# A change to a kernel

A Trainium2 kernel in raw Bass. Each change is traced through the code before it is run; then its result is given, and at the end why.

## The inputs

From the reference program:

~~~python
D_MODEL = 1024
BATCH = 1
SEQ = 256
DEPTH = 2
HEAD_DIM = 64
ROT_DIM = HEAD_DIM // 4
ROPE_THETA = 500000.0
A_HEADS = D_MODEL // HEAD_DIM
A_KV_HEADS = 4
A_GROUP = A_HEADS // A_KV_HEADS
CMP_BLOCK = 32
CMP_STRIDE = 16
CMP_HID = 256
SLC_BLOCK = 64
N_SEL = 16
NSA_WIN = 512
Q_BLOCK = 128
A_Q = A_HEADS * HEAD_DIM
A_KV = A_KV_HEADS * HEAD_DIM
A_SPLITS = tuple(A_Q + i * A_KV for i in range(7))
A_IN = A_Q + 6 * A_KV + 3 * A_HEADS
B_HEADS = D_MODEL // HEAD_DIM
B_KV_HEADS = 2
B_GROUP = B_HEADS // B_KV_HEADS
SWA_WIN = 128
SWA_BLOCK = 128
B_Q = B_HEADS * HEAD_DIM
B_KV = B_KV_HEADS * HEAD_DIM
D_FF = 2816
N_EXPERTS = 8
TOP_K = 2
D_FF_EXPERT = 3584
MOE_BLOCK = 128
N_A_LAYERS = DEPTH // 2
N_B_LAYERS = DEPTH - N_A_LAYERS
N_DENSE = (DEPTH + 1) // 2
N_MOE = DEPTH // 2
ALPHA = (2 * DEPTH) ** 0.25
BETA = (8 * DEPTH) ** -0.25
LN_EPS = 1e-5
NEG = -1e30
FORCE = 1e9
kernel_name = "yoco_nsa_swa_sink_moe_deepnorm"
_drawn_inputs = setup_inputs
def setup_inputs(seed: int = 0) -> dict:
    key = jax.random.key(seed)
    ks = jax.random.split(key, 20)
    f32 = jnp.float32
    nrm = lambda k, shape, s: jax.random.normal(k, shape, f32) * s
    return {
        "x": nrm(ks[0], (BATCH, SEQ, D_MODEL), 1.0),
        "positions": jnp.arange(SEQ, dtype=jnp.int32)[None, :] + jax.random.randint(ks[1], (BATCH, 1), 0, 4096, dtype=jnp.int32),
        "w_in_a": nrm(ks[2], (N_A_LAYERS, D_MODEL, A_IN), D_MODEL ** -0.5),
        "w_out_a": nrm(ks[3], (N_A_LAYERS, A_Q, D_MODEL), BETA * A_Q ** -0.5),
        "cmp_pos": nrm(ks[4], (N_A_LAYERS, 2, CMP_BLOCK, HEAD_DIM), 0.1),
        "cmp_w1": nrm(ks[5], (N_A_LAYERS, 2, CMP_BLOCK * HEAD_DIM, CMP_HID), (CMP_BLOCK * HEAD_DIM) ** -0.5),
        "cmp_w2": nrm(ks[6], (N_A_LAYERS, 2, CMP_HID, HEAD_DIM), CMP_HID ** -0.5),
        "w_kv_shared": nrm(ks[7], (D_MODEL, 2 * B_KV), D_MODEL ** -0.5),
        "w_q_b": nrm(ks[8], (N_B_LAYERS, D_MODEL, B_Q), D_MODEL ** -0.5),
        "w_out_b": nrm(ks[9], (N_B_LAYERS, B_Q, D_MODEL), BETA * B_Q ** -0.5),
        "sinks_b": nrm(ks[10], (N_B_LAYERS, B_HEADS), 0.5),
        "ln_g": 1.0 + nrm(ks[11], (DEPTH, 2, D_MODEL), 0.02),
        "ln_b": nrm(ks[12], (DEPTH, 2, D_MODEL), 0.02),
        "dense_w_in": nrm(ks[13], (N_DENSE, D_MODEL, 2 * D_FF), D_MODEL ** -0.5),
        "dense_w_out": nrm(ks[14], (N_DENSE, D_FF, D_MODEL), BETA * D_FF ** -0.5),
        "moe_router": nrm(ks[15], (N_MOE, D_MODEL, N_EXPERTS), D_MODEL ** -0.5),
        "moe_w_in": nrm(ks[16], (N_MOE, N_EXPERTS, D_MODEL, 2 * D_FF_EXPERT), D_MODEL ** -0.5),
        "moe_w_out": nrm(ks[17], (N_MOE, N_EXPERTS, D_FF_EXPERT, D_MODEL), BETA * D_FF_EXPERT ** -0.5),
    }
def setup_inputs(seed=0):
    import zlib
    import numpy as np
    out = dict(_drawn_inputs(seed))
    spreads = {}
    factors = {'cmp_pos': 3.519, 'sinks_b': 8.0}
    for name, (base, spread) in spreads.items():
        noise = np.random.default_rng([zlib.crc32(name.encode()), seed]).standard_normal(out[name].shape)
        drawn = base * np.exp(spread * noise) if base else spread * noise
        out[name] = __import__('jax').numpy.asarray(drawn.astype(out[name].dtype))
    for name, factor in factors.items():
        out[name] = (out[name] * factor).astype(out[name].dtype)
    return out
~~~

## The kernel

This version passes the check below. Parts that the changes do not touch are left out, as marked.

~~~python
from contextlib import ExitStack
import concourse.bass as bass
from concourse import mybir
from concourse.bass import ds
F32 = mybir.dt.float32
F32R = mybir.dt.float32r
BF16 = mybir.dt.bfloat16
I32 = mybir.dt.int32
ALU = mybir.AluOpType
ACT = mybir.ActivationFunctionType
X = mybir.AxisListType.X
P = 128
SEQ, D, HD = 256, 1024, 64
NT = SEQ // P
DC = D // P
ROT = HD // 4
ROPE_THETA = 500000.0
A_IN, A_KV = 2608, 256
CMP_STRIDE, CMP_HID = 16, 256
N_CMP = SEQ // CMP_STRIDE - 1
CMP_PAIRS = 16
FF, FFE, NE = 2816, 3584, 8
FT = FFE // 512
DEPTH = 2
ALPHA = float((2 * DEPTH) ** 0.25)
SCALE = HD ** -0.5
LN_EPS = 1e-5
NEG = -1e30
UNIT = 2048
RING = 7
SPLITS = 3
LAG, LAG_V = 4, 6
TWO_PI_PARTS = (6.28125, 1.9350051879882812e-03, 3.0199159819e-07)
def weight_items():
    items = [("in_a", c, k) for c in (2, 3, 4) for k in range(2)] + [("in_a", 5, 0)]
    items += [("in_a", 0, k) for k in range(2)]
    items += [("cmp", c, k) for c in range(2) for k in range(2)]
    items += [("in_a", 1, k) for k in range(2)]
    items += [("out_a", c, k) for k in range(2) for c in range(2)]
    items += [("dense_in", c, part) for c in range(FF // 256) for part in range(2)]
    items += [("dense_out", 0, k) for k in range(FF // 256)]
    items += [("q_b", 0, k) for k in range(2)] + [("kv", 0, 0)] + [("q_b", 1, k) for k in range(2)]
    items += [("out_b", c, k) for k in range(2) for c in range(2)]
    return items
ITEMS = weight_items()
N_FIRST = len(ITEMS)
AT = {}
for _n, (_kind, _, _) in enumerate(ITEMS):
    AT.setdefault(_kind, _n)
EXPERT = []
for _f in range(FT):
    EXPERT += [("g", _f, 0), ("g", _f, 1), ("u", _f, 0), ("u", _f, 1)]
    if _f >= 2:
        EXPERT += [("o", _f - 2, 0), ("o", _f - 2, 1)]
for _f in (FT - 2, FT - 1):
    EXPERT += [("o", _f, 0), ("o", _f, 1)]
PER_EXPERT = len(EXPERT)
SLOTS = RING + 4
_ORDER = [(N_FIRST + n) % RING for n in range(RING)] + list(range(RING, SLOTS))
_SHORT = -PER_EXPERT % SLOTS
_ROUNDS = -(-PER_EXPERT // SLOTS)
SLOT = [s for r in range(_ROUNDS) for s in _ORDER[:SLOTS - (r >= _ROUNDS - _SHORT)]]
assert len(SLOT) == PER_EXPERT and PER_EXPERT % SPLITS == 0
def last_in_slot(k):
    return next(j for j in range(k - 1, k - 1 - PER_EXPERT, -1) if SLOT[j % PER_EXPERT] == SLOT[k])
LAST_GU = [EXPERT.index(("u", f, 1)) for f in range(FT)]
TURN_AFTER = [LAST_GU[0] + 4, LAST_GU[1] + 4] + [LAST_GU[f] + 2 for f in range(2, FT)]
ROWS_AT = 16
EXPERT_WORK = {PER_EXPERT + SPLITS - 1: [("y", 0)]}
for _f in range(FT):
    EXPERT_WORK.setdefault(LAST_GU[_f] + SPLITS, []).append(("act", _f))
for _f in range(FT):
    EXPERT_WORK.setdefault(TURN_AFTER[_f] + SPLITS, []).append(("turn", _f))
EXPERT_WORK.setdefault(24, []).append(("build", 0))
EXPERT_WORK.setdefault(PER_EXPERT - 1, []).append(("rows", 0))
def attention_jobs(order, nbr):
    jobs = []
    for pb, tiles in enumerate(order):
        left = {tt: [(b, h0) for b in range(2) for h0 in range(0, 4, 512 // (nbr * P * (tt + 1)))] for tt in range(NT)}
        size = {tt: len(left[tt]) for tt in range(NT)}
        for t in tiles:
            if t in "xy":
                jobs.append(("cmp", 0, 0, "xy".index(t), 0, 16, 32, False, False))
                continue
            tt = int(t)
            b, h0 = left[tt].pop(0)
            jobs.append(("main", pb, b, tt, h0, 512 // (nbr * P * (tt + 1)), P * (tt + 1),
                         len(left[tt]) == size[tt] - 1, not left[tt]))
    return jobs
JOBS_A = attention_jobs(("101010111xy011", "001010111111"), 2)
JOBS_B = attention_jobs(("101101", "011011"), 1)
def mains(jobs, upto):
    return sum(1 for j in jobs[:upto] if j[0] == "main")
def by_pool(job):
    return job[0] == "main" and job[3] == 1
def pooled(jobs, upto):
    return sum(1 for j in jobs[:upto] if by_pool(j))
PROJ_A = [(k, n, tt, w) for n, (k, w) in enumerate(
    [("cmpkv", 512), ("slckv", 512), ("winkv", 512), ("gate", 48), ("q0", 512), ("q1", 512)]) for tt in range(NT)]
PROJ_B = [(k, n, tt, w) for n, (k, w) in enumerate([("qb0", 512), ("kv", 256), ("qb1", 512)]) for tt in range(NT)]
FIRST_A, LAST_A = [0, 2, 4, 6, 7, 13], [1, 3, 5, 6, 8, 14]
FIRST_B, LAST_B = [AT["q_b"] + n for n in (0, 2, 3)], [AT["q_b"] + n for n in (1, 2, 4)]
STAGED_A, LATE_A = (4, 6), (5, 7)
STAGED_B, LATE_B = (2, 3), (3, 4)
ROUND_A, SPLIT_A = (10, 16, len(JOBS_A) + 1), (12, 18, len(JOBS_A) + 2)
ROUND_B, SPLIT_B = (6, len(JOBS_B), len(JOBS_B) + 1), (8, len(JOBS_B) + 1, len(JOBS_B) + 2)
N_DENSE = FF // 256
TURNS = {"cmpkv": 2, "slckv": 1, "winkv": 1, "gate": 1, "q0": 2, "q1": 2, "kv": 1, "qb0": 1, "qb1": 1}
def decoder_kernel(nc, x, positions, w_in_a, w_out_a, cmp_pos, cmp_w1, cmp_w2, w_kv_shared, w_q_b, w_out_b,
                   sinks_b, ln_g, ln_b, dense_w_in, dense_w_out, moe_router, moe_w_in, moe_w_out, out):
    ctx = ExitStack()
    with ctx:
        def sb(name, shape, dt=F32):
            return ctx.enter_context(nc.sbuf_tensor(name, shape, dt))
        def sem(name):
            return ctx.enter_context(nc.semaphore(name))
# ... lines 117 to 166 left out
        there_i = sb("there_i", [P, 2, NT, 1], I32)
        there_g = sb("there_g", [P, 2, NT, 1])
        bound = sb("bound", [P, 1])
        base = [-(-nc.sbuf_base // 64) * 64]
        def place(*parts):
            size = 0
            found = []
            for name, shape, dt in parts:
                found.append(nc.alloc_sbuf_tensor_at(name, shape, dt, offset=base[0]))
                n = 4
                for x_ in shape[1:]:
                    n *= x_
                size = max(size, n)
            base[0] += size
            return found if len(found) > 1 else found[0]
# ... lines 182 to 185 left out
        pre, cmp_l = place(("pre", [P, NT, D], F32), ("cmp_l", [P, 2, CMP_PAIRS, 64], F32R))
# ... lines 187 to 189 left out
        arena, arena_r = place(("arena", [P, 12800], F32), ("arena_r", [P, 12800], F32R))
        def room(at, *shape, of=None):
            n = 1
            for x_ in shape:
                n *= x_
            v = (arena if of is None else of)[:, at:at + n]
            names = "abcd"[:len(shape)]
            if len(shape) > 1:
                v = v.rearrange(f"p ({' '.join(names)}) -> p {' '.join(names)}", **dict(zip(names[1:], shape[1:])))
            return v
# ... lines 200 to 213 left out
        pcT = [room(10752, 4, P), room(11264, 4, P)]
        ex = [room(8704 + 512 * k, 512) for k in range(LAG)] + [pre[:, 1, 512:D]]
        pT = pre[:, :, :].rearrange("p t d -> p (t d)")[:, 0:512 * (LAG_V - LAG + 1)]\
            .rearrange("p (k n) -> p k n", n=512)
        actTh = room(0, FF // P, SEQ, of=arena_r)
# ... lines 219 to 235 left out
        bank = [ctx.enter_context(nc.psum_tensor(f"bank{i}", [P, 512], F32)) for i in range(8)]
        landed = [sem(f"landed{i}") for i in range(SLOTS)]
        rounded = sem("rounded")
        split = sem("split")
# ... lines 240 to 290 left out
        gap_exp = sem("gap_exp")
        sel_ready = sem("sel_ready")
        ranked = sem("ranked")
        plan_ready = sem("plan_ready")
        e_pick = sem("e_pick")
        e_put = sem("e_put")
        e_silu = sem("e_silu")
        e_act = sem("e_act")
        e_turned = sem("e_turned")
        e_high = sem("e_high")
        e_low = sem("e_low")
        e_putT = sem("e_putT")
        e_putT_moved = sem("e_putT_moved")
        e_rows = sem("e_rows")
        e_rows_high = sem("e_rows_high")
        e_rows_low = sem("e_rows_low")
        e_y = sem("e_y")
        y_stored = sem("y_stored")
        there_ready = sem("there_ready")
        found = sem("found")
        summed_rows = sem("summed_rows")
        added = sem("added")
        rows_stored = sem("rows_stored")
        e_y_high = sem("e_y_high")
        e_y_low = sem("e_y_low")
        e_back = sem("e_back")
        e_added = sem("e_added")
        done = sem("done")
        zeros_ready = sem("zeros_ready")
        zero_filled = sem("zero_filled")
        rows_ready = sem("rows_ready")
        scattered = sem("scattered")
        xg_landed = sem("xg_landed")
        xb = nc.dram_tensor("xb", [(2 * NE + 1) * P, D], F32)
        xb_by_turn = xb.rearrange("(s p) n -> s p n", p=P)
        in_a = w_in_a[0].rearrange("(c p) n -> p c n", p=P)
        d_in = dense_w_in[0].rearrange("(c p) n -> p c n", p=P)
        d_out = dense_w_out[0].rearrange("(c p) n -> p c n", p=P)
        q_b = w_q_b[0].rearrange("(c p) (b a n) -> p c b a n", p=P, b=2, a=2)
        kv_w = w_kv_shared.rearrange("(c p) n -> p c n", p=P)
        e_in = moe_w_in[0].rearrange("e (c p) n -> e p c n", p=P)
        e_out = moe_w_out[0].rearrange("e (c p) n -> e p c n", p=P)
        out_a = w_out_a[0].rearrange("(a b r d) n -> b d a r n", a=2, b=2, r=4, d=HD)
        out_b = w_out_b[0].rearrange("(b r d) n -> b d r n", b=2, r=8, d=HD)
        def start_item(sp, n):
# ... lines 336 to 346 left out
            elif kind in ("out_a", "out_b"):
                for b in range(2):
                    dst = slot[b * HD:(b + 1) * HD, :].rearrange("p (r n) -> p r n", r=4)
                    cols = slice(512 * c, 512 * c + 512)
                    src = out_a[b, :, k, :, cols] if kind == "out_a" else out_b[b, :, 4 * k:4 * k + 4, cols]
                    sp.dma_start(dst, src).then_inc(sig, 16)
            elif kind == "dense_in":
# ... lines 354 to 363 left out
        def size_of(n):
            return DC * 48 if n < N_FIRST and ITEMS[n][:2] == ("in_a", 5) else UNIT
        BEFORE = [32 * sum(1 for n in range(N_FIRST) if n % RING == s) for s in range(RING)] + [0] * 4
        def out_bank(proj, j):
            if j >= len(proj) - NT:
                return 7 - j % NT
            if proj[j][0] == "gate":
                return 0
            return (j - len(proj) + (2 if proj is PROJ_A else 0)) % 4
        def score_bank(jobs, i):
            return bank[(i - len(jobs)) % 4]
        def slot_of(n):
            return slot_at[n % RING if n < N_FIRST else SLOT[n - N_FIRST]]
        def expert_landed(eng, i, k):
            s = SLOT[k % PER_EXPERT]
            nth = sum(1 for j in range(k + 1) if SLOT[j % PER_EXPERT] == s)
            eng.wait_ge(landed[s], BEFORE[s] + 16 * nth + 16 * SLOT.count(s) * i)
        def expert_used(eng, i, k):
            eng.wait_ge(used, N_FIRST + k + 1 + PER_EXPERT * i)
        def moved(eng, n):
            if n >= 0:
                mine = [m for m in range(n + 1) if MOVER[m] == MOVER[n]]
                eng.wait_ge(moved_v if MOVER[n] == "v" else moved_a, len(mine))
        T_X = 0
        T_A = T_X + 4
        first_a = [T_A + sum(TURNS[p[0]] for p in PROJ_A[:j]) for j in range(len(PROJ_A) - NT)]
        T_HID = first_a[-1] + TURNS["q0"]
        T_JA = T_HID + 1
        def number_turns(start, jobs, late, each):
            of_jobs, of_late = [], []
            for i in range(len(jobs) + LAG):
                if i >= LAG:
                    of_jobs.append(start)
                    start += 1
                if i in late:
                    of_late.append(start)
                    start += each
            return of_jobs, of_late, start
# ... lines 402 to 404 left out
        T_B = T_H2 + 4
        first_b = [T_B + sum(TURNS[p[0]] for p in PROJ_B[:j]) for j in range(len(PROJ_B) - NT)]
        T_JB = first_b[-1] + TURNS["kv"]
        job_b, late_b, T_H3 = number_turns(T_JB, JOBS_B, LATE_B, TURNS["qb1"])
        first_b += late_b
        T_END = T_H3 + 4
        def turns_of(proj, first, j):
            return range(first[j], first[j] + TURNS[proj[j][0]])
        MOVER = ["v" if n % 2 else "a" for n in range(T_END)]
        TBANK = [4 + n % 4 if n < first_a[8] else 4 + n % 2 for n in range(T_END)]
# ... lines 415 to 428 left out
        def _(sp):
            sp.wait_ge(x_landed, 16)
            for n in range(N_FIRST):
                if n >= RING:
                    sp.wait_ge(split, n - RING + 1)
                start_item(sp, n)
            def expert_item(i, k, expert, first=False):
                kind, f, half = EXPERT[k]
                s = SLOT[k]
                before = last_in_slot(k)
                if not first or before >= 0:
                    sp.wait_ge(split, N_FIRST + before + 1 + PER_EXPERT * i)
                elif s < RING:
                    sp.wait_ge(split, max(n for n in range(N_FIRST) if n % RING == s) + 1)
                elif s < RING + 2:
                    sp.wait_ge(heads_out, 8)
                else:
                    sp.wait_ge(routed, 1)
                if kind == "o":
                    src = e_out[ds(expert, 1), :, 4 * f + 2 * half:4 * f + 2 * half + 2, :]
                    dst = slot_at[s].rearrange("p (c n) -> p c n", c=2)
                else:
                    at = (kind == "u") * FFE + 512 * f
                    src = e_in[ds(expert, 1), :, 4 * half:4 * half + 4, at:at + 512]
                    dst = slot_at[s].rearrange("p (c n) -> p c n", c=4)
                sp.dma_start(dst, src.rearrange("e p c n -> (e p) c n")).then_inc(landed[s], 16)
            for k in range(PER_EXPERT):
                if k == ROWS_AT:
                    sp.wait_ge(scattered, 16 * 4)
                    sp.wait_ge(e_added, 1)
                    sp.wait_ge(e_rows, 2)
                    sp.dma_start(xg, xb_by_turn[1]).then_inc(xg_landed, 16)
                expert_item(0, k, 0, first=True)
            sp.sem_inc(y_stored, 1)
            sp.wait_ge(plan_ready, 1)
            last = sp.value_load(turns_i[0:1, 0:1], min_val=NE - 1, max_val=2 * NE - 1)
            def store_rows(i):
                sp.wait_ge(e_y, 2 * i)
                sp.dma_start(xb_by_turn[ds(i - 1, 1)].rearrange("e p n -> (e p) n"), ysb).then_inc(y_stored, 16)
            with sp.Fori(1, last) as i:
                for k in range(PER_EXPERT):
                    if k == ROWS_AT:
                        store_rows(i)
                        sp.wait_ge(e_rows, 2 * i + 2)
                        sp.dma_start(xg, xb_by_turn[ds(i + 1, 1)].rearrange("e p n -> (e p) n")).then_inc(xg_landed, 16)
                    expert_item(i, k, i % NE)
            for k in range(PER_EXPERT):
                if k == ROWS_AT:
                    store_rows(last)
                expert_item(last, k, NE - 1)
            for n in range(4):
                sp.wait_ge(h_ready, 12 + n + 1)
                tt, cols = n // 2, slice(512 * (n % 2), 512 * (n % 2) + 512)
                sp.dma_start(out[0, tt * P:tt * P + P, cols], h[:, tt, cols]).then_inc(done, 16)
            sp.wait_ge(done, 16 * 4)
        @block.gpsimd
        def _(pool):
            n = [0]
            def step(ins):
                n[0] += 1
                ins.then_inc(consts_step, 1)
                pool.wait_ge(consts_step, n[0])
            step(pool.memset(ident[:, :], 0.0))
            step(pool.affine_select(out=ident[:, :], in_=ident[:, :], compare_op=ALU.not_equal, fill=1.0, base=0,
                                    pattern=[[-1, P]], channel_multiplier=1))
            pool.sem_inc(ident_ready, 1)
            step(pool.tensor_copy(identb[:, :], ident[:, :]))
            pool.sem_inc(ident_ready, 1)
            for j in range(ROT // 2):
                step(pool.memset(freq[:, j:j + 1], float(ROPE_THETA ** (-2.0 * j / ROT))))
# ... lines 499 to 529 left out
            def copy_unturned(j):
                s = stage[:, j % 2, :].rearrange("p (a g d) -> p a g d", a=2, d=HD)
                pool.wait_ge(staged_a, j + 1)
                pool.tensor_copy(s[:, 1, :, ROT:], s[:, 0, :, ROT:]).then_inc(staged_p, 1)
            for tt in range(NT):
                copy_unturned(len(PROJ_A) - 2 * NT + tt)
            def normalize(jobs, before):
                for i, job in enumerate(jobs):
                    if jobs is JOBS_A and i in STAGED_A:
                        copy_unturned(len(PROJ_A) - NT + STAGED_A.index(i))
                    if by_pool(job):
                        w = job[6]
                        pool.wait_ge(weighed, before + pooled(jobs, i + 1))
                        for k in range(512 // w):
                            e = ex[i % (LAG + 1)][:, k * w:k * w + w]
                            ins = pool.tensor_scalar(e, e, rg[:, i % 8, k:k + 1], None, ALU.mult)
                        ins.then_inc(normed, 1)
            normalize(JOBS_A, 0)
            pool.wait_ge(h_ready, 4)
            pool.memset(zeros, 0.0).then_inc(zeros_ready, 1)
            pool.wait_ge(h_ready, 8)
            pool.memset(vpad, 0.0).then_inc(padded, 1)
            normalize(JOBS_B, pooled(JOBS_A, len(JOBS_A)))
            pool.wait_ge(h_ready, 12)
            pool.tensor_scalar(pre[:, :, :], h[:, :, :], ALPHA, None, ALU.mult).then_inc(e_added, 1)
            pool.wait_ge(zero_filled, 16 * 2)
            pool.wait_ge(rows_ready, 1)
            for tt in range(NT):
                for k in range(2):
                    pool.indirect_dma_start(xb[:, :], bass.IndirectOffsetOnAxis(ap=rows_i[:, k, tt, :], axis=0),
                                            h[:, tt, :], None).then_inc(scattered, 16)
            pool.wait_ge(there_ready, 1)
            last = pool.value_load(turns_i[0:1, 0:1], min_val=NE - 1, max_val=2 * NE - 1)
            pool.wait_ge(y_stored, 16 * last + 1)
            pool.wait_ge(e_rows, 2 * last + 2)
            pool.sem_inc(rows_stored, 1)
            for tt in range(NT):
                for k in range(2):
                    if tt:
                        pool.wait_ge(summed_rows, k + 1)
                    pool.indirect_dma_start(h[:, k, :], None, xb[:, :],
                                            bass.IndirectOffsetOnAxis(ap=there_i[:, k, tt, :], axis=0)).then_inc(found, 16)
                pool.wait_ge(found, 32 * (tt + 1))
                for k in range(2):
                    pool.tensor_scalar(h[:, k, :], h[:, k, :], there_g[:, k, tt, :], None, ALU.mult).then_inc(added, 1)
                    pool.wait_ge(added, 4 * tt + 2 * k + 1)
                    pool.tensor_tensor(pre[:, tt, :], pre[:, tt, :], h[:, k, :], ALU.add).then_inc(added, 1)
                    pool.wait_ge(added, 4 * tt + 2 * k + 2)
                    pool.sem_inc(summed_rows, 1)
        @block.scalar
        def _(act_e):
            act_e.dma_start(h[:, :, :], x[0].rearrange("(t p) d -> p t d", p=P)).then_inc(x_landed, 16)
            act_e.dma_start(pos_i[:, :], positions[0].rearrange("(t p) -> p t", p=P),
                            allow_slow_non_contiguous=True).then_inc(pos_landed, 16)
            act_e.dma_start(posr[:, :, :], cmp_pos[0].rearrange("v (j a) d -> j v (a d)", a=2)).then_inc(small_landed, 16)
            for kv in range(2):
                for twice in range(2):
                    act_e.dma_start(w2[:, kv, :, twice, :], cmp_w2[0, kv].rearrange("(c p) d -> p c d", p=P))\
                         .then_inc(small_landed, 16)
            act_e.dma_start(router[:, :, :], moe_router[0].rearrange("(c p) e -> p c e", p=P),
                            allow_slow_non_contiguous=True).then_inc(small_landed, 16)
            act_e.dma_start(sink[:, :], sinks_b[0:1, :].to_broadcast([P, 16])).then_inc(small_landed, 16)
            def load_norm(k):
                for part, src in enumerate((ln_g, ln_b)):
                    act_e.dma_start(lnp[:, part, :], src[k // 2, k % 2:k % 2 + 1, :].to_broadcast([P, D]))\
                         .then_inc(ln_landed, 16)
            n_round = [0]
            def split_weights(upto):
                for n in range(n_round[0], upto):
                    if n < N_FIRST:
                        act_e.wait_ge(landed[n % RING], 32 * (n // RING + 1))
                    else:
                        expert_landed(act_e, 0, n - N_FIRST)
                    if n >= SPLITS:
                        act_e.wait_ge(used, n - SPLITS + 1)
                    size = size_of(n)
                    act_e.activation(wh[:, n % SPLITS, 0:size], slot_of(n)[:, 0:size], ACT.Copy).then_inc(rounded, 1)
                n_round[0] = max(n_round[0], upto)
            def turn_h(first, tt):
                for q in range(2):
                    n = 2 * tt + q
                    act_e.wait_ge(turned, first + n + 1)
                    act_e.activation(hTh[:, 4 * q:4 * q + 4, tt * P:tt * P + P],
                                     bank[TBANK[first + n]][:, :].rearrange("p (c n) -> p c n", c=4), ACT.Copy)\
                         .then_inc(high, 1)
# ... lines 615 to 649 left out
            def take_turned(j, proj, first):
                for t, n in enumerate(turns_of(proj, first, j)):
                    if MOVER[n] == "a":
                        copy_projection(act_e, n, proj[j], t)
            def copy_projection(eng, n, p, t):
                kind, _, tt, _ = p
                eng.wait_ge(turned, n + 1)
                src = bank[TBANK[n]]
                cols = slice(tt * P, tt * P + P)
                if kind == "cmpkv":
                    act_e.activation(kcvT[0:64, t, :, cols], src[0:64, :].rearrange("p (g n) -> p g n", g=4), ACT.Copy)
                    lo = 1 if tt == 0 else 0
                    act_e.activation(kcvT[64:128, t, :, tt * P + lo - 1:tt * P + P - 1],
                                     src[64:128, :].rearrange("p (g n) -> p g n", g=4)[:, :, lo:], ACT.Copy)\
                         .then_inc(moved_a, 1)
                elif kind in ("slckv", "winkv"):
                    act_e.activation(kT[:, :, int(kind == "winkv"), cols],
                                     src[:, 0:256].rearrange("p (g n) -> p g n", g=2), ACT.Copy).then_inc(moved_a, 1)
                elif kind in ("q0", "q1"):
                    pb = int(kind[-1])
                    act_e.activation((qrT if t else qT)[:, 4 * pb:4 * pb + 4, cols],
                                     src[:, :].rearrange("p (g n) -> p g n", g=4), ACT.Copy, scale=SCALE)\
                         .then_inc(moved_a, 1)
                elif kind == "kv":
                    act_e.activation(kT[:, 0, 0, cols], src[:, 0:P], ACT.Copy).then_inc(moved_a, 1)
                else:
                    pb = int(kind[-1])
                    act_e.activation(qrT[:, 4 * pb:4 * pb + 4, cols],
                                     src[:, :].rearrange("p (g n) -> p g n", g=4), ACT.Copy, scale=SCALE)\
                         .then_inc(moved_a, 1)
            def projections(proj, base, first, last, upto):
                for m in range(upto):
                    split_weights(last[m] + SPLITS)
                    if m >= 1:
                        for tt in range(NT):
                            take_turned(NT * (m - 1) + tt, proj, first)
                    for tt in range(NT):
                        stage_part(NT * m + tt, proj, base, first, last)
                    if m == 1 and proj is PROJ_A:
                        act_e.wait_ge(cmp_sum, 1)
                        act_e.activation(cmp_h[:, :, :, :], cmp_in, ACT.Copy).then_inc(cmp_high, 1)
# ... lines 691 to 714 left out
            def along_b(i):
                for tt in range(NT):
                    if i == STAGED_B[tt]:
                        stage_part(len(PROJ_B) - NT + tt, PROJ_B, len(PROJ_A), first_b, LAST_B)
                    if i == LATE_B[tt]:
                        take_turned(len(PROJ_B) - NT + tt, PROJ_B, first_b)
# ... lines 721 to 757 left out
            def norm_part(k, first):
                for tt in range(NT):
                    act_e.wait_ge(var_ready, NT * k + tt + 1)
                    act_e.activation(std[:, tt, 0:1], std[:, tt, 1:2], ACT.Sqrt).then_inc(std_ready, 1)
                    if k < 3:
                        turn_h(first, tt)
                if k < 3:
                    load_norm(k + 1)
# ... lines 766 to 794 left out
            def split_expert(i, k):
                expert_landed(act_e, i, k)
                expert_used(act_e, i, k - SPLITS)
                n = N_FIRST + k
                act_e.activation(wh[:, n % SPLITS, :], slot_at[SLOT[k % PER_EXPERT]], ACT.Copy).then_inc(rounded, 1)
# ... lines 800 to 803 left out
            def take_rows(value):
                for q in range(2):
                    act_e.wait_ge(e_rows, 2 * value + q - 1)
                    act_e.activation(xgTh[:, 4 * q:4 * q + 4, :],
                                     bank[2 + q][:, :].rearrange("p (c n) -> p c n", c=4), ACT.Copy)\
                         .then_inc(e_rows_high, 1)
# ... lines 810 to 843 left out
            def ready(n):
                pe.wait_ge(split, n + 1)
            def part(n, tile, size=UNIT):
                return tile[:, n % SPLITS, 0:size]
            def product(out_, lhs, rhs, start, stop):
                (lh, ll), (rh, rl) = lhs, rhs
                pe.matmul(out_, lh, rh, start=start, stop=False, skip_group_check=True)
                pe.matmul(out_, ll, rh, start=False, stop=False, skip_group_check=True)
                return pe.matmul(out_, lh, rl, start=False, stop=stop, skip_group_check=True)
            def both(n, depth, size=UNIT):
                return [part(n, tile, size).rearrange("p (c n) -> p c n", c=depth) for tile in (wh, wl)]
            def turn(n, sources):
                before = [m for m in range(n) if TBANK[m] == TBANK[n]]
                if before:
                    moved(pe, before[-1])
                b = bank[TBANK[n]]
                at = 0
                for src in sources:
                    rows = src.shape[0]
                    ins = pe.transpose(b[:, at:at + rows], src, ident[0:rows, 0:rows])
                    at += rows
                ins.then_inc(turned, 1)
            def turn_h(first):
                for n in range(4):
                    tt, q = n // 2, n % 2
                    turn(first + n, [h[:, tt, (4 * q + c) * P:(4 * q + c + 1) * P] for c in range(4)])
            def keep_warm(b, n):
                for _ in range(n):
                    pe.matmul(bank[b][:, :].rearrange("p (k n) -> p k n", n=P), identb[:, :],
                              identb[:, :].rearrange("p (k n) -> p k n", k=1).to_broadcast([P, 4, P]), start=True, stop=True)
# ... lines 874 to 896 left out
            def project_gates(n):
                ready(n)
                wts = both(n, DC, DC * 48)
                for c in range(DC):
                    ins = product(bank[0][0:48, 0:SEQ], [t[:, c, :] for t in wts], [t[:, c, :] for t in (hTh, hTl)],
                                  c == 0, c == DC - 1)
                ins.then_inc(used, 1)
            def project(m, proj, first_item, last):
                if proj[NT * m][0] == "gate":
                    project_gates(first_item[m])
                    return
                for n in range(first_item[m], last[m] + 1):
                    for tt in range(NT):
                        project_part(m, proj, n, first_item[m], tt)
            def out_banks_free(m, base):
                if base + NT * m == NT:
                    pe.wait_ge(post_moved, 1)
                if base + NT * m >= 4:
                    pe.wait_ge(staged_v, base + NT * m - 2)
            def bank_free(b, before):
                moved(pe, [n for n in range(before) if TBANK[n] == b][-1])
# ... lines 918 to 937 left out
            def projections(proj, base, first, first_item, last, upto):
                for m in range(upto):
                    out_banks_free(m, base)
                    project(m, proj, first_item, last)
                    if m >= 1:
                        for tt in range(NT):
                            turn_projection(NT * (m - 1) + tt, proj, base, first)
# ... lines 945 to 982 left out
            def late_a_turn(tt):
                turn_projection(len(PROJ_A) - NT + tt, PROJ_A, 0, first_a)
            def along_b(i):
                if i < NT:
                    project_part(2, PROJ_B, LAST_B[2], FIRST_B[2], i)
            def late_b_turn(tt):
                turn_projection(len(PROJ_B) - NT + tt, PROJ_B, len(PROJ_A), first_b)
# ... lines 990 to 1086 left out
            def mix_out(n0, heads):
                for tt in range(NT):
                    pe.wait_ge(heads_out, heads - 1 + tt)
                    for half in range(2):
                        mix_part(n0, 1, half, tt)
            def next_h(k, first, tt):
                keep_warm(3 if k == 1 else 7, (17, 6)[tt])
                for n in range(2 * tt, 2 * tt + 2):
                    pe.wait_ge(h_ready, 4 * k + n + 1)
                    q = n % 2
                    turn(first + n, [h[:, tt, (4 * q + c) * P:(4 * q + c + 1) * P] for c in range(4)])
# ... lines 1098 to 1182 left out
            def gather():
                pe.wait_ge(e_pick, 1)
                for c in range(DC):
                    for tt in range(NT):
                        ins = pe.matmul(bank[2 + c // 4][:, (c % 4) * P:(c % 4) * P + P], h[:, tt, c * P:c * P + P],
                                        pick[:, tt, :], start=(tt == 0), stop=(tt == NT - 1))
                    if c % 4 == 3:
                        ins.then_inc(e_rows, 1)
            def turn_rows(i):
                pe.wait_ge(xg_landed, 16 * i + 16)
                for c in range(DC):
                    ins = pe.transpose(bank[2 + c // 4][:, (c % 4) * P:(c % 4) * P + P], xg[:, c * P:c * P + P], ident[:, :])
                    if c % 4 == 3:
                        ins.then_inc(e_rows, 1)
            def scatter(n):
                if n == 0:
                    pe.wait_ge(e_putT_moved, 1)
                if n < 2:
                    pe.wait_ge(e_y_low, n + 1)
                tt, half = n // 2, n % 2
                pe.matmul(bank[n][:, :], putT[:, tt, :], yh[:, 512 * half:512 * half + 512], start=True, stop=False)
                pe.matmul(bank[n][:, :], putT[:, tt, :], yl[half], start=False, stop=True).then_inc(e_back, 1)
# ... lines 1205 to 1257 left out
        def _(dve):
            n_step = [0]
            def step(ins):
                n_step[0] += 1
                ins.then_inc(dve_step, 1)
                dve.wait_ge(dve_step, n_step[0])
            n_split = [0]
            def split_weights(upto):
                for n in range(n_split[0], upto):
                    dve.wait_ge(rounded, n + 1)
                    size = size_of(n)
                    dve.tensor_tensor(wl[:, n % SPLITS, 0:size], slot_of(n)[:, 0:size],
                                      wh[:, n % SPLITS, 0:size].bitcast(F32), ALU.subtract).then_inc(split, 1)
                n_split[0] = max(n_split[0], upto)
            n_high = [0]
            def turn_h(first):
                for n in range(4):
                    tt, q = n // 2, n % 2
                    n_high[0] += 1
                    dve.wait_ge(high, n_high[0])
                    there = (slice(None), slice(4 * q, 4 * q + 4), slice(tt * P, tt * P + P))
                    dve.tensor_tensor(hTl[there], bank[TBANK[first + n]][:, :].rearrange("p (c n) -> p c n", c=4),
                                      hTh[there].bitcast(F32), ALU.subtract).then_inc(moved_v, 1)
# ... lines 1281 to 1294 left out
            step(dve.tensor_tensor(r, turns, r, ALU.max))
            dve.tensor_scalar(r, r, -1.0, 1.5707963267948966, ALU.mult, ALU.add).then_inc(trig_in, 1)
            dve.wait_ge(trig, 2)
            dve.tensor_copy(cc[:, :, 8:16], cc[:, :, 0:8])
# ... lines 1299 to 1306 left out
            def rotate(src, dst, tt, heads):
                wide = [P, heads, ROT]
                c = cc[:, tt, :].rearrange("p (a n) -> p a n", a=1).to_broadcast(wide)
                s = ss[:, tt, :].rearrange("p (a n) -> p a n", a=1).to_broadcast(wide)
                dve.tensor_tensor(rot1[:, 0:heads, :], src, c, ALU.mult)
                step(dve.tensor_tensor(rot2[:, 0:heads, :], src, s, ALU.mult))
                dve.tensor_tensor(dst[..., 0:8], rot1_of(dst, heads, 0), rot2_of(dst, heads, 8), ALU.add)
                return dve.tensor_tensor(dst[..., 8:16], rot1_of(dst, heads, 8), rot2_of(dst, heads, 0), ALU.add)
            def rot1_of(dst, heads, at):
                v = rot1[:, 0:heads, at:at + 8]
                return v.rearrange("p (b r) d -> p b r d", b=2) if len(dst.shape) == 4 else v
            def rot2_of(dst, heads, at):
                v = rot2[:, 0:heads, at:at + 8]
                return v.rearrange("p (b r) d -> p b r d", b=2) if len(dst.shape) == 4 else v
# ... lines 1321 to 1375 left out
            def build_cmp_in():
                moved(dve, first_a[2] - 1)
                moved(dve, first_a[2] - 2)
                for kv in range(2):
                    for g in range(4):
                        by_row = kcvT[:, kv, g, :].rearrange("p (n s two) -> p s n two", s=8, two=2)[:, :, :, 0]
                        for upper in range(2):
                            pos = posT[:, kv, 8 * upper:8 * upper + 8].rearrange("p (j n) -> p j n", n=1)\
                                .to_broadcast([P, 8, N_CMP])
                            ins = dve.tensor_tensor(cmp_in[:, kv, 8 * upper:8 * upper + 8, 16 * g:16 * g + N_CMP],
                                                    by_row[:, :, upper:upper + N_CMP], pos, ALU.add)
                ins.then_inc(cmp_sum, 1)
# ... lines 1388 to 1429 left out
            def along_b(i):
                for tt in range(NT):
                    if i == STAGED_B[tt]:
                        stage_part(len(PROJ_B) - NT + tt, PROJ_B, len(PROJ_A), first_b)
                    if i == LATE_B[tt]:
                        take_turned(len(PROJ_B) - NT + tt, PROJ_B, first_b)
# ... lines 1436 to 1510 left out
            def chained(ins):
                n_step[0] += 1
                ins.then_inc(dve_step, 1)
            def add_mix(b, tt, half):
                cols = slice(512 * half, 512 * half + 512)
                step(dve.scalar_tensor_tensor(out=pre[:, tt, cols], in0=h[:, tt, cols], scalar=ALPHA,
                                              in1=bank[b][:, :], op0=ALU.mult, op1=ALU.add))
                chained(dve.bn_stats(stats[:, tt, half, :], pre[:, tt, cols]))
            def center(tt):
                dve.wait_ge(dve_step, n_step[0])
                step(dve.bn_aggr(mv[:, tt, :], stats[:, tt, :, :].rearrange("p a b -> p (a b)")))
                dve.tensor_scalar(std[:, tt, 1:2], mv[:, tt, 1:2], LN_EPS, None, ALU.add).then_inc(var_ready, 1)
                chained(dve.scalar_tensor_tensor(out=pre[:, tt, :], in0=pre[:, tt, :], scalar=mv[:, tt, 0:1],
                                                 in1=lnp[:, 0, :], op0=ALU.subtract, op1=ALU.mult))
            def scale(k, tt):
                dve.wait_ge(std_ready, NT * k + tt + 1)
                step(dve.reciprocal(std[:, tt, 1:2], std[:, tt, 0:1]))
                for q in range(2):
                    cols = slice(512 * q, 512 * q + 512)
                    dve.scalar_tensor_tensor(out=h[:, tt, cols], in0=pre[:, tt, cols], scalar=std[:, tt, 1:2],
                                             in1=lnp[:, 1, cols], op0=ALU.mult, op1=ALU.add).then_inc(h_ready, 1)
            def norm(k, banks, mixes, after, first):
                split_weights(after + 2)
# ... lines 1534 to 1552 left out
            for c in range(N_DENSE + 1):
# ... lines 1554 to 1560 left out
                if c >= 1:
                    dve.wait_ge(act_high, c)
                    there = (slice(None), slice(2 * c - 2, 2 * c), slice(None))
                    dve.tensor_tensor(actTl[there], silu[:, (c - 1) % 2, :].rearrange("p (a n) -> p a n", a=2),
                                      actTh[there].bitcast(F32), ALU.subtract).then_inc(act_low, 1)
# ... lines 1566 to 1573 left out
            def build_pick():
                for tt in range(NT):
                    ins = dve.tensor_scalar(pick[:, tt, :], slots[:, :], slotx[:, tt, 0:1], None, ALU.is_equal)
                ins.then_inc(e_pick, 1)
            logits = bank[6][:, 256:256 + NT * NE].rearrange("p (t e) -> p t e", t=NT)
# ... lines 1579 to 1585 left out
            def pick_largest(values, m, x_, onehot):
                step(dve.tensor_reduce(m, values, X, ALU.max))
                step(dve.tensor_tensor(best, values, m.to_broadcast(wide), ALU.is_equal))
                step(dve.tensor_tensor(best, best, order[:, :, :], ALU.mult))
                step(dve.tensor_reduce(x_, best, X, ALU.max))
                step(dve.tensor_tensor(onehot, best, x_.to_broadcast(wide), ALU.is_equal))
            pick_largest(logits, m1, x1, pick1)
            step(dve.scalar_tensor_tensor(out=rest, in0=pick1, scalar=NEG, in1=logits, op0=ALU.mult, op1=ALU.add))
            pick_largest(rest, m2, x2, pick2)
            dve.tensor_tensor(gap, m2, m1, ALU.subtract).then_inc(gap_ready, 1)
            step(dve.tensor_tensor(sel, pick1, pick2, ALU.add))
            dve.tensor_copy(selb[:, :, :], sel).then_inc(sel_ready, 1)
            dve.wait_ge(ranked, 1)
            step(dve.tensor_scalar(tmp, bank[7][:, 0:NT * NE].rearrange("p (t e) -> p t e", t=NT), 1.0, None, ALU.add))
            step(dve.tensor_tensor(at_rank, tmp, sel, ALU.mult))
            step(dve.tensor_scalar(slotx[:, :, 0:NE], at_rank, -1.0, None, ALU.add))
            build_pick()
            step(dve.tensor_scalar(slotx[:, :, NE:2 * NE], at_rank, -1.0 - P, None, ALU.add))
            step(dve.tensor_reduce(cnt[:, 0:1], bank[7][:, 2 * NE:3 * NE], X, ALU.max))
            step(dve.tensor_scalar(cnt[:, 1:2], cnt[:, 0:1], float(P), None, ALU.is_gt))
            dve.tensor_scalar(turns_i[:, :], cnt[:, 1:2], float(NE), float(NE - 1), ALU.mult, ALU.add)\
               .then_inc(plan_ready, 1)
            dve.wait_ge(gap_exp, 1)
            step(dve.tensor_scalar(den, egap, 1.0, None, ALU.add))
            step(dve.reciprocal(g1, den))
            step(dve.tensor_tensor(g2, egap, g1, ALU.mult))
            step(dve.tensor_tensor(gw, pick1, g1.to_broadcast(wide), ALU.mult))
            step(dve.tensor_tensor(tmp, pick2, g2.to_broadcast(wide), ALU.mult))
            dve.tensor_tensor(gatex[:, :, 1:1 + NE], gw, tmp, ALU.add)
            step(dve.tensor_tensor(gatex[:, :, 1 + NE:1 + 2 * NE], gw, tmp, ALU.add))
            def take_rows(value):
                for q in range(2):
                    dve.wait_ge(e_rows_high, 2 * value + q - 1)
                    there = (slice(None), slice(4 * q, 4 * q + 4), slice(None))
                    dve.tensor_tensor(xgTl[there], bank[2 + q][:, :].rearrange("p (c n) -> p c n", c=4),
                                      xgTh[there].bitcast(F32), ALU.subtract).then_inc(e_rows_low, 1)
            dve.sem_inc(e_act, 1)
            take_rows(1)
            step(dve.tensor_scalar(best, at_rank, float(P), float(NE * P - P), ALU.is_gt, ALU.mult))
            step(dve.tensor_tensor(best, best, at_rank, ALU.add))
            step(dve.tensor_tensor(best, best, first_row[:, :, :], ALU.add))
            for k, chosen in enumerate((pick1, pick2)):
                step(dve.tensor_tensor(rest, best, chosen, ALU.mult))
                step(dve.tensor_reduce(rows_f[:, k, :, :], rest, X, ALU.add))
            dve.tensor_copy(rows_i[:, :, :, :], rows_f[:, :, :, :]).then_inc(rows_ready, 1)
            step(dve.tensor_scalar(bound[:, :], cnt[:, 1:2], float(NE * P), float(NE * P - P), ALU.mult, ALU.add))
            step(dve.tensor_scalar(there_f[:, :, :, :], rows_f[:, :, :, :], bound[:, :], None, ALU.is_lt))
            step(dve.tensor_tensor(there_g[:, 0, :, :], there_f[:, 0, :, :], g1, ALU.mult))
            step(dve.tensor_tensor(there_g[:, 1, :, :], there_f[:, 1, :, :], g2, ALU.mult))
            step(dve.tensor_tensor(there_f[:, :, :, :], there_f[:, :, :, :], rows_f[:, :, :, :], ALU.mult))
            dve.tensor_copy(there_i[:, :, :, :], there_f[:, :, :, :]).then_inc(there_ready, 1)
            def expert_step(i, last=False):
                for k in range(SPLITS, PER_EXPERT + SPLITS):
                    for what, f in EXPERT_WORK.get(k, ()):
                        if what == "act":
                            dve.wait_ge(e_silu, i * FT + f + 1)
                            expert_used(dve, i, LAST_GU[f])
                            dve.wait_ge(e_turned, i * FT + max(f - 1, 0) + 1)
                            dve.tensor_tensor(act[:, f % 2, :], esilu[:, f % 2, :], bank[2 * (f % 2) + 1][:, :], ALU.mult)\
                               .then_inc(e_act, 1)
                        elif what == "turn":
                            dve.wait_ge(e_high, i * FT + f + 1)
                            dve.tensor_tensor(eactTl[:, f % 2, :, :], bank[4 + f % 2][:, :].rearrange("p (c n) -> p c n", c=4),
                                              eactTh[:, f % 2, :, :].bitcast(F32), ALU.subtract).then_inc(e_low, 1)
                        elif what == "y" and last:
                            for half in range(2):
                                dve.wait_ge(e_y_high, half + 1)
                                dve.tensor_tensor(yl[half], bank[6 + half][:, :],
                                                  yh[:, 512 * half:512 * half + 512].bitcast(F32), ALU.subtract)\
                                   .then_inc(e_y_low, 1)
                        elif what == "y":
                            expert_used(dve, i, PER_EXPERT - 1)
                            dve.wait_ge(y_stored, 16 * i + 1)
                            dve.tensor_copy(ysb[:, 512:1024], bank[7][:, :]).then_inc(e_y, 1)
                        elif what == "build" and last:
                            for tt in range(NT):
                                ins = dve.tensor_scalar(put[:, tt, :], slots[:, :], slotx[:, tt, ds(i, 1)],
                                                        None, ALU.is_equal)
                            ins.then_inc(e_put, 1)
                        elif what == "rows" and last:
                            dve.wait_ge(e_putT, 1)
                            dve.tensor_copy(putT, bank[5][:, 0:2 * P].rearrange("p (t n) -> p t n", t=NT))\
                               .then_inc(e_putT_moved, 1)
                        elif what == "rows":
                            take_rows(i + 2)
                    if k < PER_EXPERT or not last:
                        n = N_FIRST + k
                        dve.wait_ge(rounded, n + 1 + PER_EXPERT * i)
                        dve.tensor_tensor(wl[:, n % SPLITS, :], slot_at[SLOT[k % PER_EXPERT]],
                                          wh[:, n % SPLITS, :].bitcast(F32), ALU.subtract).then_inc(split, 1)
            dve.wait_ge(plan_ready, 1)
            last = dve.value_load(turns_i[0:1, 0:1], min_val=NE - 1, max_val=2 * NE - 1)
            with dve.Fori(0, last) as i:
                expert_step(i)
            expert_step(last, last=True)
            def add_last(tt):
                for half in range(2):
                    n = 2 * tt + half
                    dve.wait_ge(e_back, n + 1)
                    cols = slice(512 * half, 512 * half + 512)
                    dve.scalar_tensor_tensor(out=pre[:, tt, cols], in0=bank[n][:, :], scalar=gatex[:, tt, ds(last + 1, 1)],
                                             in1=pre[:, tt, cols], op0=ALU.mult, op1=ALU.add).then_inc(e_added, 1)
            dve.wait_ge(ln_landed, 32 * 4)
            for tt in range(NT):
                dve.wait_ge(summed_rows, 2 * tt + 2)
                add_last(tt)
                dve.wait_ge(e_added, 3 + 2 * tt)
                for half in range(2):
                    chained(dve.bn_stats(stats[:, tt, half, :], pre[:, tt, 512 * half:512 * half + 512]))
                center(tt)
            for tt in range(NT):
                scale(3, tt)
_INS = ['x', 'positions', 'w_in_a', 'w_out_a', 'cmp_pos', 'cmp_w1', 'cmp_w2', 'w_kv_shared', 'w_q_b', 'w_out_b',
        'sinks_b', 'ln_g', 'ln_b', 'dense_w_in', 'dense_w_out', 'moe_router', 'moe_w_in', 'moe_w_out']
def kernel(**inputs):
    import numpy as _np
    import concourse.bacc as _bacc
    from concourse import mybir as _mybir
    from concourse.bass_utils import run_bass_kernel_spmd as _run
    nc = _bacc.Bacc("TRN2", target_bir_lowering=False, num_devices=1)
    arrays, args = {}, []
    for name in _INS:
        a = _np.ascontiguousarray(inputs[name])
        arrays[f"in_{name}_dram"] = a
        args.append(nc.dram_tensor(f"in_{name}_dram", a.shape, _mybir.dt.from_np(a.dtype), kind="ExternalInput").ap())
    args.append(nc.dram_tensor("out_0_dram", (1, SEQ, D), F32, kind="ExternalOutput").ap())
# ... lines 1712 to 1715 left out
~~~

## The check

Each version is built for the chip and then run in the instruction-level simulator with its race detector on. The run must end, and the outputs must be finite and agree with the reference within bounds. A version can fail by a data race, a semaphore race, a deadlock, NaN or inf, wrong values, a read of memory that it has not written, or a refusal by the build. The simulator fills memory that was never written with NaN and refuses most reads of bytes that still belong to an earlier tile.

## Change 1, to the kernel above

~~~diff
--- before.py
+++ after.py
@@ -72,6 +72,8 @@
 for _f in range(FT):
     EXPERT_WORK.setdefault(TURN_AFTER[_f] + SPLITS, []).append(("turn", _f))
 EXPERT_WORK.setdefault(24, []).append(("build", 0))
+for _n in range(8):
+    EXPERT_WORK.setdefault((26, 36)[_n // 4] + _n % 4, []).append(("sum", _n))
 EXPERT_WORK.setdefault(PER_EXPERT - 1, []).append(("rows", 0))
 def attention_jobs(order, nbr):
     jobs = []
@@ -309,7 +311,6 @@
         there_ready = sem("there_ready")
         found = sem("found")
         summed_rows = sem("summed_rows")
-        added = sem("added")
         rows_stored = sem("rows_stored")
         e_y_high = sem("e_y_high")
         e_y_low = sem("e_y_low")
@@ -566,16 +567,9 @@
             for tt in range(NT):
                 for k in range(2):
                     if tt:
-                        pool.wait_ge(summed_rows, k + 1)
+                        pool.wait_ge(summed_rows, 2 * k + 2)
                     pool.indirect_dma_start(h[:, k, :], None, xb[:, :],
                                             bass.IndirectOffsetOnAxis(ap=there_i[:, k, tt, :], axis=0)).then_inc(found, 16)
-                pool.wait_ge(found, 32 * (tt + 1))
-                for k in range(2):
-                    pool.tensor_scalar(h[:, k, :], h[:, k, :], there_g[:, k, tt, :], None, ALU.mult).then_inc(added, 1)
-                    pool.wait_ge(added, 4 * tt + 2 * k + 1)
-                    pool.tensor_tensor(pre[:, tt, :], pre[:, tt, :], h[:, k, :], ALU.add).then_inc(added, 1)
-                    pool.wait_ge(added, 4 * tt + 2 * k + 2)
-                    pool.sem_inc(summed_rows, 1)
         @block.scalar
         def _(act_e):
             act_e.dma_start(h[:, :, :], x[0].rearrange("(t p) d -> p t d", p=P)).then_inc(x_landed, 16)
@@ -1662,6 +1656,16 @@
                                 ins = dve.tensor_scalar(put[:, tt, :], slots[:, :], slotx[:, tt, ds(i, 1)],
                                                         None, ALU.is_equal)
                             ins.then_inc(e_put, 1)
+                        elif what == "sum" and last:
+                            tt, k, half = f // 4, f // 2 % 2, f % 2
+                            cols = slice(512 * half, 512 * half + 512)
+                            dve.wait_ge(found, 32 * tt + 32)
+                            if f == 0:
+                                dve.wait_ge(e_added, 1)
+                            if k:
+                                dve.wait_ge(summed_rows, 4 * tt + half + 1)
+                            dve.scalar_tensor_tensor(out=pre[:, tt, cols], in0=h[:, k, cols], scalar=there_g[:, k, tt, :],
+                                                     in1=pre[:, tt, cols], op0=ALU.mult, op1=ALU.add).then_inc(summed_rows, 1)
                         elif what == "rows" and last:
                             dve.wait_ge(e_putT, 1)
                             dve.tensor_copy(putT, bank[5][:, 0:2 * P].rearrange("p (t n) -> p t n", t=NT))\
@@ -1687,7 +1691,7 @@
                                              in1=pre[:, tt, cols], op0=ALU.mult, op1=ALU.add).then_inc(e_added, 1)
             dve.wait_ge(ln_landed, 32 * 4)
             for tt in range(NT):
-                dve.wait_ge(summed_rows, 2 * tt + 2)
+                dve.wait_ge(summed_rows, 4 * tt + 4)
                 add_last(tt)
                 dve.wait_ge(e_added, 3 + 2 * tt)
                 for half in range(2):
~~~

### Trace

1. The hunks, in order.
 - EXPERT_WORK gains eight `("sum", _n)` entries, at k = 26, 27, 28, 29 and 36, 37, 38, 39.
 - The semaphore `added` is dropped.
 - In the gpsimd block, the wait before the second pair of gathers becomes `summed_rows, 2 * k + 2`. The wait on `found`, the multiply into h, the add into pre and the increments of `summed_rows` go away.
 - In DVE's expert_step a "sum" branch appears, reading h, there_g and pre, writing pre, waiting on `found`, `e_added` and `summed_rows`, and incrementing `summed_rows`.
 - In DVE's tail, the wait becomes `summed_rows, 4 * tt + 4`.

2. The table. FT = 7, so EXPERT holds 7*4 + 7*2 = 42 items. LAST_GU is 3, 7, 11, 17, 23, 29, 35. "act" therefore falls at 6, 10, 14, 20, 26, 32, 38, and "turn" at 10, 14, 16, 22, 28, 34, 40. "build" is at 24, "rows" at 41 and "y" at 44. DVE walks k from 3 to 44, so all eight sums are reached. At 26 the list is act 4, then sum 0; at 38 it is act 6, then sum 6. In a turn that is not the last, `elif what == "sum" and last` is false. Both "rows" branches compare the name as well, so nothing is emitted. The ACT and PE expert_step bodies are partly left out; how they treat an unknown name is not shown, and the verdict does not rest on it.

3. Decoding f: `tt, k, half = f // 4, f // 2 % 2, f % 2`. f = 0 gives (0,0,0), 1 gives (0,0,1), 2 gives (0,1,0), 3 gives (0,1,1), 4 gives (1,0,0), 7 gives (1,1,1). Each pair of tt and half receives both k contributions exactly once. Each term is h times there_g plus pre, as the removed pair of Pool operations computed it. The values agree.

4. Does the second term read pre before the first has landed? f = 2 reads pre[:, 0, 0:512], which f = 0 wrote. DVE program order does not make a read-after-write safe: the Trainium skill's VectorE page says that the drain is no visibility fence. The added line `dve.wait_ge(summed_rows, 4 * tt + half + 1)` asks for 1 at f = 2, 2 at f = 3, 5 at f = 6 and 6 at f = 7. The counts after f = 0, 1, 4, 5 are 1, 2, 5, 6. Each wait names its producer exactly.

5. Who wrote pre before f = 0? Pool's `pre = h * ALPHA` increments `e_added` to 1, and f = 0 waits for `e_added` ≥ 1. The other printed increments of `e_added` are in add_last, after expert_step, so 1 can only mean Pool's. That one Pool instruction covers both tt, and f = 4 comes later on the same DVE queue, so pre[:, 1] is covered too.

6. Does h hold gathered rows when it is read? The first two gathers add 32 to `found`, and f = 0..3 wait for 32. f = 4..7 wait for 64. Could 32 be met by one first gather plus a second-round one? A second-round gather needs `summed_rows` ≥ 2, which needs f = 0 and f = 1 complete, which needed `found` ≥ 32. No other increments can meet that wait.

7. Can the second round overwrite h too early? For tt = 1, k = 0 the wait is 2: f = 0 and f = 1 have read h[:, 0]. For k = 1 it is 4: f = 2 and f = 3 have read h[:, 1]. The old wait on `found` in Pool also ordered gather against gather on the same half of h. That order now goes through DVE: 32 seen, sums complete, then `summed_rows`. The chain is whole.

8. h before the first gather. Pool issues it after `y_stored` reaches 16*last + 1, and SP's first store comes after its `scattered, 16 * 4` wait, so the scatters out of h are done. `e_rows` ≥ 2*last + 2 puts PE's gather() reads of h earlier too. These lines are unchanged.

9. Deadlock is the real new risk: DVE now stalls inside the last turn for Pool, and Pool waits on SP, ACT and PE.
 - `y_stored`: SP issues store_rows(last) at its k = 16 of the last turn. Reaching it needs splits of items in earlier slot uses only; with eleven slots these lie well before k = 16. DVE at k = 26 has already issued splits through k = 25.
 - That store waits for `e_y` ≥ 2*last. DVE's share was issued at k = 44 of turn last-1, before expert_step(last). The other share is not among the printed lines (ACT's expert_step is partly left out), and belongs to the previous turn's result.
 - `e_rows` ≥ 2*last + 2: DVE's take_rows at k = 41 of turn last-1 has value last + 1 and waits for `e_rows_high` up to 2*last + 2. ACT's take_rows gives that only after `e_rows` of 2*last + 2. So it has been met before DVE enters the last turn.
 - `there_ready` is incremented by DVE ahead of its loop.
 So `found` = 32 needs nothing that DVE issues after k = 26.

10. The second stall, at k = 36, waits for `found` ≥ 64. Pool needs `summed_rows` 2 and 4, which come from k = 27 and 29 with f = 1 and f = 3. Those are issued earlier on DVE, so there is no cycle.

11. The tail. Before add_last(0) the wait is 4, after f = 3; before add_last(1) it is 8, after f = 7. The sums total 8, so neither wait hangs and both precede the reads of pre. add_last then takes `e_added` from 1 to 3, matching `3 + 2 * tt`, and to 5 for tt = 1. scale(3) overwrites h only after that, with `found` ≥ 64 and `summed_rows` ≥ 8 already waited on.

12. Operands. in0 and in1 are fp32 SBUF [128, 512], and the scalar there_g[:, k, tt, :] is [128, 1] fp32. The tensors start at partition 0, so the VectorE page's different-quadrant hang does not arise. there_g was written by DVE inside `step`, which waits for completion. in1 and out are the same elements, read and written in step.

13. Removed names. `added` occurs in no printed line afterwards. The removed Pool blocks took their own waits with them, and `rows_stored` is unaffected. Other tensors that might share pre's bytes are partly unprinted, but Pool wrote pre in this same stretch with no tighter start.

14. Weighing. The riskiest new access is the second gather into h[:, k], whose ordering moved to another engine; `pool.wait_ge(summed_rows, 2 * k + 2)` closes it. The read of pre at f = 2 is closed by the `4 * tt + half + 1` wait. The new stall in DVE's last turn has all its suppliers upstream. What remains is the unseen dispatch on the other engines. The forecast is a pass.

Verdict before the run: it passes the check (chance of passing: 90 in 100).

### Result

The version failed with a data race.

~~~text
RaceCondition: Single-core race (core 0)
READ(ring_49) without proper synchronization with prior op WRITE(ring_49) that updates landed5 to 768, but this READ only waited on landed5 >= 752. The prior op is SDMA packets on HWDGE queue of SP (qSPDynamicHW) engines 0,1,2,3,4,5,6,7,8,9,10,11,12,13,14,15 (#413 on engine 0).
Prior Instruction I-803 :  SP DMACopy wait:S[split]>=R[SP_tmp_800] out=[dt.float32@ring_49_set+10240:[[14336, 128], [512, 4], [1, 512]]] in=[dt.float32@in_moe_w_in_dram_set+51383296:[[7168, 128], [917504, 4], [1, 512]]] queue=qSPDynamicHW mode=Copy oob_is_err=True cce_op=AluOpType.bypass single_packet=False ant_dge_precooked=True  update:S[landed5]+=16
Current Instruction I-8340 : DVE TensorTensor wait:S[rounded]>=R[DVE_tmp_8337] out=[dt.float32r@wl_51_set+2048:[[6144, 128], [1, 2048]]] in=[dt.float32@ring_49_set+10240:[[14336, 128], [1, 2048]], dt.float32@wh_50_set+2048:[[6144, 128], [1, 2048]]] op=AluOpType.subtract  update:S[split]++1
~~~

## Trying a fix

The message names a DVE subtract from ring+10240 (slot 5) into wl+2048 that knows only landed5 >= 752, against SP's write raising landed5 to 768. BEFORE[5] is 256 and each turn adds 64, so those counts belong to turn 7's items k = 22 and k = 32. The reader's index is neither: N_FIRST = 61 gives 83 % 3 = 2 and 93 % 3 = 0, while item 0 gives slot 5 and 61 % 3 = 1. Change 1 set this off with `tt, k, half = f // 4, f // 2 % 2, f % 2`, which overwrites the loop's own `k`. In the last turn the split below then takes item 0 at k = 26, with an old, already met `rounded` target, while slot 5 is being refilled. All eight sums turn k into 0 or 1. The repair must keep the loop's k; a separate name in the branch does so for all eight.

~~~diff
--- before.py
+++ after.py
@@ -1658,12 +1658,12 @@
                             ins.then_inc(e_put, 1)
                         elif what == "sum" and last:
-                            tt, k, half = f // 4, f // 2 % 2, f % 2
+                            tt, choice, half = f // 4, f // 2 % 2, f % 2
                             cols = slice(512 * half, 512 * half + 512)
                             dve.wait_ge(found, 32 * tt + 32)
                             if f == 0:
                                 dve.wait_ge(e_added, 1)
-                            if k:
+                            if choice:
                                 dve.wait_ge(summed_rows, 4 * tt + half + 1)
-                            dve.scalar_tensor_tensor(out=pre[:, tt, cols], in0=h[:, k, cols], scalar=there_g[:, k, tt, :],
+                            dve.scalar_tensor_tensor(out=pre[:, tt, cols], in0=h[:, choice, cols], scalar=there_g[:, choice, tt, :],
                                                      in1=pre[:, tt, cols], op0=ALU.mult, op1=ALU.add).then_inc(summed_rows, 1)
                         elif what == "rows" and last:
~~~

With `choice` in the sum branch, the splits after k = 26 to 29 and 36 to 39 again take their own slot, their own part of wl and their own `rounded` target, so each waits for the item it reads. No count changes: eight sums, `summed_rows` up to 8, `found` up to 64. The remaining risk is a fault the early race hid, in the new DVE stalls or in the unprinted dispatch of ACT and PE. Both look unlikely. Chance of passing: 91 in 100.

The patched version passed the check.

The run confirms that giving the sum branch its own name removes the race and that no second fault stops the check; the patched version was not run on a chip. The patch cures the fault: each split in the last turn again takes its own item. It adds no wait and gives up nothing of the change; the eight sums stay on DVE.

## Why change 1 failed

A name assigned inside a branch belongs to the whole Python function, and a `for` loop resets its variable only at the next iteration. This scoping rule is Python's own. Before the change, no branch in the printed `expert_step` assigned `k`, so `n = N_FIRST + k` always named the item of that iteration.

On a chip the failing version would be harmed as well: besides the unordered read, the low parts of items 26 to 29 and 36 to 39 are never formed.

The trace in hindsight. Step 3 failed. It decoded `tt, k, half = f // 4, f // 2 % 2, f % 2` and checked only the sum's own operands, as if `k` were local to the branch. The enclosing line is `for k in range(SPLITS, PER_EXPERT + SPLITS):`, and after the branch comes `if k < PER_EXPERT or not last:` with `n = N_FIRST + k`. Carrying f = 0 at iteration 26 into those lines shows the wrong item before any run.

Step 9 counted DVE's splits only through k = 25, which do serve their own items, and looked only at blocking; it did not ask what iterations 26 onward split. The increments of `split` keep their number, so no count falls short; they announce items that were not split. Step 14's remaining doubt, dispatch on the other engines, was misplaced: the patched version passed with that dispatch unchanged.

The orderings through `found`, `summed_rows` and `e_added` in steps 4 to 7, 10 and 11 hold on recount.

To carry over. When a branch added inside a Python loop that emits instructions assigns names, compare each with the loop variables and with the other names that later statements read, and trace those statements with the new value.
